# A change to a kernel

A Trainium2 kernel in raw Bass. Each change is traced through the code before it is run; then its result is given, and at the end why.

## The inputs

From the reference program:

~~~python
D_MODEL = 1024
BATCH = 1
SEQ = 512
DEPTH = 1
HEAD_DIM = 128
HEADS_PER_GROUP = 4
ATTN_GROUPS = ((128, 1), (512, 4), (2048, 16))
N_ATTN_GROUPS = len(ATTN_GROUPS)
ATTN_HEADS = HEADS_PER_GROUP * N_ATTN_GROUPS
ATTN_QK_WIDTH = ATTN_HEADS * HEAD_DIM
ATTN_OUT_WIDTH = HEADS_PER_GROUP * HEAD_DIM
BLOCK = 128
ROPE_THETA = 500000.0
ROPE_DIM = HEAD_DIM // 4
SSM_WIDTH = 512
SSM_GROUP = 16
SSM_GROUPS = SSM_WIDTH // SSM_GROUP
SSM_STATE = 64
DT_MIN = 0.001
DT_MAX = 0.1
D_FF = -(-8 * D_MODEL // (3 * 256)) * 256
PLE_DIM = 256
EPS = 1e-6
IN_WIDTH = 3 * ATTN_QK_WIDTH + SSM_WIDTH + 2 * D_MODEL
D_RNN = 1280
RNN_BLOCK = 64
N_RNN_BLOCKS = D_RNN // RNN_BLOCK
CONV_WIDTH = 4
LRU_C = 8.0
N_HEADS_MLA = 16
QK_NOPE = 64
QK_ROPE = 32
V_HEAD = 64
Q_LORA = 384
KV_LORA = 256
ROPE_THETA_2 = 10000.0
Q_BLOCK = 128
D_FF_2 = 2816
FFN_CONV = 3
D_IN = D_RNN + Q_LORA + KV_LORA + QK_ROPE + 2 * D_MODEL
_drawn_inputs = setup_inputs
def setup_inputs(seed=0):
    out = dict(first_inputs(seed))
    for name, value in second_inputs(seed + 1).items():
        if name != "x":
            out[name + "_2"] = value
    return out
def setup_inputs(seed=0):
    import zlib
    import numpy as np
    out = dict(_drawn_inputs(seed))
    spreads = {}
    factors = {'g_mix': 4.196,
     'a_re': 64.0,
     'a_im': 3.316,
     'log_dt': 3.399,
     'b_re': 4.681,
     'b_im': 4.644,
     'c_re': 4.599,
     'c_im': 4.662,
     'b_ada_2': 3.9,
     'norm1_g_2': 8.0,
     'conv_b_2': 7.179,
     'b_gate_a_2': 64.0,
     'b_gate_x_2': 59.294,
     'q_norm_g_2': 8.0,
     'w_uq_2': 2.888,
     'kv_norm_g_2': 8.0,
     'norm2_g_2': 8.0,
     'ffn_conv_b_2': 34.467,
     'final_g_2': 7.57}
    for name, (base, spread) in spreads.items():
        noise = np.random.default_rng([zlib.crc32(name.encode()), seed]).standard_normal(out[name].shape)
        drawn = base * np.exp(spread * noise) if base else spread * noise
        out[name] = __import__('jax').numpy.asarray(drawn.astype(out[name].dtype))
    for name, factor in factors.items():
        out[name] = (out[name] * factor).astype(out[name].dtype)
    return out
~~~

## The kernel

This version passes the check below. Parts that the changes do not touch are left out, as marked.

~~~python
import math
from contextlib import ExitStack
import numpy as np
import concourse.bass as bass
from concourse import mybir
F32 = mybir.dt.float32
F32R = mybir.dt.float32r
BF16 = mybir.dt.bfloat16
I32 = mybir.dt.int32
ALU = mybir.AluOpType
ACT = mybir.ActivationFunctionType
AX = mybir.AxisListType.X
ADD, SUB, MUL, MAX, MIN = ALU.add, ALU.subtract, ALU.mult, ALU.max, ALU.min
T = 512
CB = 8
W = CB * 128
NRAW, NHL = 4, 3
# ... lines 18 to 25 left out
SMALL = [("g_mix", 8), ("g_ffn", 8), ("g_final", 8), ("n1", 8), ("n2", 8), ("gf2", 8), ("b_ada", 48),
# ... lines 27 to 34 left out
NSMALL = _o
HALF, S_N1, S_N2, S_GF = 94, 32, 40, 48
ST_M, ST_D, ST_1, ST_2, ST_R1, ST_R12, ST_V2, ST_K, ST_Q, ST_N3, ST_F, ST_SP, ST_MM, ST_MD = (
    0, 48, 96, 100, 104, 108, 112, 116, 120, 124, 128, 132, 202, 218)
SHARED = {}
for _sem, _kinds in {
        "copied": "hi_a u_raw rb_sb bT ple lat grnn uv_a gmla rows_sb sel_r vn T y4 brep qn q_sb kn k_sb v_sb raw rawb raw2 rawb2 gs fin_a kr_a",
        "sigmoids": "gate gsig gb_s pg_s lru_r lru_i grnn_s gmla_s",
# ... lines 43 to 49 stand in the diff
        "roped": "ropes ropeq ropek",
        "ssm_dve": "ssm_t scan yt lam",
        "turned": "bTp vtr ptr0 ptr1 rows otr"}.items():
    for _kind in _kinds.split():
        SHARED[_kind] = _sem
class Counts:
    def __init__(self, nc, ctx):
        self.nc, self.ctx = nc, ctx
# ... lines 58 to 63 left out
    def sig(self, kind, *key, by=1):
        name = SHARED.get(kind, kind)
        n = self.total.get(name, 0) + by
        self.total[name] = n
        if (kind,) + key in self.value:
            raise ValueError(f"{kind} {key} twice")
        self.value[(kind,) + key] = n
        return self.sem(kind), by
    def at(self, kind, *key):
        if self.known is None:
            return self.sem(kind), 1
        return self.sem(kind), self.known[(kind,) + key]
    def start(self):
        self.known, self.value, self.total = self.value, {}, {}
class Dry:
# ... lines 79 to 82 left out
    tensor_tensor_scan = stream_shuffle = reciprocal = dma_start = op
X_RAW = range(51, 59)
XG, RBS = [(22, 23), (24, 25), (26, 27), (28, 29), (67, 68), (69, 70), (71, 72), (73, 74)], 66
# ... lines 86 to 99 left out
GATE = [57, 53, 77, 55, 56, 76, 59, 60, 61, 62, 58, 79, 51, 52, 75, 54]
SIG, NORMED = (43, 44), (42, 43, 44)
HS = range(34, 42)
# ... lines 103 to 113 left out
QL, KL = [(49, 50), (30, 31), (72, 73)], [(32, 33), (47, 48)]
# ... lines 115 to 121 left out
ACTS2 = [(42 + 2 * m, 43 + 2 * m) for m in range(11)]
XS = [(20, 21), (22, 23), (24, 25), (26, 27), (28, 29), (42, 43), (44, 45), (46, 47)]
XS2 = [(16, 17), (18, 19), (20, 21), (22, 23), (27, 28), (29, 30), (31, 32), (42, 43)]
OG, OT = range(0, 8), range(8, 16)
# ... lines 126 to 135 left out
def program(nc, blocks, wst, xT, pT, small, consts, pos1, pos2, cT, wadaT, bcmp, ccmp, gblk, spare, spare2, us, ys, shd, out):
    ctx = ExitStack()
    with ctx:
        def sb(name, shape, dt=F32):
            return ctx.enter_context(nc.sbuf_tensor(name, shape, dt))
        raw = sb("raw", [128, NRAW * W])
        whi = sb("whi", [128, NHL * W], F32R)
        wlo = sb("wlo", [128, NHL * W], F32R)
        sm = sb("sm", [128, NSMALL])
        ident = sb("ident", [128, 128])
        ones = sb("ones", [128, 128])
        maskb = sb("maskb", [128, 7 * 128], BF16)
        mod = sb("mod", [128, 48])
        scl = sb("scl", [128, 96])
        stat = sb("stat", [128, 240])
# ... lines 151 to 158 left out
        B = [ctx.enter_context(nc.psum_tensor(f"bank{i}", [128, 512], F32))[:, :] for i in range(8)]
        counts = Counts(nc, ctx)
        sig, at = counts.sig, counts.at
        def now(kind):
            return counts.sem(kind), counts.total[kind]
        def F(i, n=1):
            return tf[i] if n == 1 else wide[i]
        def R(i):
            return tr[i]
        def col(name, i=0, n=1):
            return sm[:, SOFF[name] + i:SOFF[name] + i + n]
        def half(ap, c):
            return ap[:, 256 * c:256 * c + 256].rearrange("p (i c) -> p i c", i=16)
        first, done = {}, {}
        def made(name, m):
            return at("blk", done[name, m])
        def chunk_at(name, m):
            return first.get((name, m), 0) // CB
        def on_pool(c):
            return first.get(("uq", 0), 10 ** 6) // CB <= c <= first.get(("pm", 2), 0) // CB or c == first.get(("up", 0), 0) // CB + 4
        def lo_at(c):
            return at("log" if on_pool(c) else "lov", c)
        M_PREV, M_DIAG, M_BLK, M_LAST, FAR = 0, 128, 256, 896, 3.0e38
        def score_parts(g, part):
            if g:
# ... lines 184 to 188 left out
        def tensor(e):
            count = [0]
            def blk(name, k, m, bank, hi, lo, start, stop):
                n = count[0]
                count[0] += 1
                c = n // CB
                if n == 0:
                    e.wait_ge(*at("lo_a"))
                elif n % CB == 0 or n == 4:
                    e.wait_ge(*lo_at(c))
                blocks[n:n + 1] = [(name, k, m[1] if type(m) is tuple else m)]
                first.setdefault((name, m), n)
                done[name, m] = n
                o = c % NHL * W + n % CB * 128
                e.matmul(bank, whi[:, o:o + 128], hi, start=start, stop=False)
                e.matmul(bank, whi[:, o:o + 128], lo, start=False, stop=False)
                e.matmul(bank, wlo[:, o:o + 128], hi, start=False, stop=stop).then_inc(*sig("blk", n))
            def proj(name, m, bank, ops, ks=None, k0=0, need=None):
                for k in range(len(ops)) if ks is None else ks:
                    if need:
                        e.wait_ge(*at("oplo", need, k))
                    hi, lo = ops[k]
                    blk(name, k0 + k, m, bank, R(hi), R(lo), k == 0, k == len(ops) - 1)
            def proj2(a, ma, ba, b, mb, bb, ops, need, k0=0):
                for k in range(len(ops)):
                    proj(a, ma, ba, ops, [k], k0, need)
                    proj(b, mb, bb, ops, [k], k0)
            def total(name, acc, bank, last=7):
                e.wait_ge(*at("acc", name, last))
                for j in range(4):
# ... lines 219 to 235 stand in the diff
            def spread(name, dg, bank):
                e.wait_ge(*at("dg", name))
                e.matmul(bank, ones[:, :], F(dg), start=True, stop=True).then_inc(*sig("rb", name))
            def turn(bank, tile, n, kind, *key):
                for c in range(n):
                    ins = e.transpose(bank[:, c * 128:(c + 1) * 128], F(tile)[:, c * 128:(c + 1) * 128], ident[:, :])
                ins.then_inc(*sig(kind, *key))
            e.wait_ge(*at("ones"))
            for _ in range(14):
                e.matmul(B[7][:, 0:128], ones[:, :], ones[:, :], start=True, stop=True)
# ... lines 246 to 258 left out
            def score(b, part):
# ... lines 260 to 266 left out
                elif b >= 3:
# ... lines 268 to 304 left out
            def ssm_b(j):
                e.wait_ge(*at("bT", j, 1))
                e.wait_ge(*at("u4", j, 3))
                for c in range(2):
                    for k in range(4):
                        ks = slice(k * 128, (k + 1) * 128)
                        ins = e.matmul(B[5 + c][:, ks], F(BT[c])[:, ks], F(U4)[:, ks], start=True, stop=True)
                ins.then_inc(*sig("bu", j))
            def ssm_c(j):
                e.wait_ge(*at("T", j, 3))
                e.wait_ge(*at("state", j))
                for k in range(4):
                    ks, o = slice(k * 128, (k + 1) * 128), 160 * k + 32
# ... lines 318 to 332 left out
            def share(h):
# ... lines 334 to 336 left out
                for g in range(3):
                    if h:
                        e.wait_ge(*at("omul", h - 1, g))
                    e.matmul(B[2 + g], R(SELR)[0:64, h * 128:(h + 1) * 128], R(SHARE[g])[0:64, :], start=True, stop=True).then_inc(*sig("bc", h, g))
# ... lines 341 to 441 left out
            def gate_rnn(i):
# ... lines 443 to 447 left out
                for c in range(2):
                    for x in range(2):
                        of, to = slice(64 * x, 64 * x + 64), slice(64 * (x ^ c), 64 * (x ^ c) + 64)
# ... lines 451 to 485 left out
            for hf in range(2):
                bs = []
                for k in range(2):
# ... lines 489 to 498 left out
                    hi, lo = KL[k]
                    for j in range(4):
                        js = slice(j * 128, (j + 1) * 128)
# ... lines 502 to 506 left out
                        e.matmul(bs[j], R(hi)[:, js], wlo[:, o:o + 512], start=False, stop=k == 1).then_inc(*sig("blk", n + j))
# ... lines 508 to 547 left out
            def mscore(h, n):
# ... lines 549 to 563 left out
                e.matmul(bk[:, 0:w], F(QM[h % 2])[K, n * 128:(n + 1) * 128], F(KM[h % 2])[K, 0:w], start=True, stop=True,
                         skip_group_check=True).then_inc(*sig("msc", h, n))
# ... lines 566 to 577 left out
            def mtimes(h, kb):
# ... lines 579 to 585 left out
                for x in (h - 1, h):
                    rows_ = slice(64 * (x % 2), 64 * (x % 2) + 64)
                    vo = x % 8 * 64
                    e.matmul(B[7][rows_, c0:512], F(VS[x // 8][kb])[:, vo:vo + 64], F(PTM[x % 2][kb])[:, c0:512],
                             start=kb == 0, stop=True, skip_group_check=True).then_inc(*sig("mpv", x, kb))
# ... lines 591 to 676 left out
            def bank2(x, *freed_by):
                e.wait_ge(*at(*freed[-4]))
                freed.append(freed_by)
                return B[x % 4]
            freed[:] = [("gmla", 7), ("mmax", 15, 1), ("mg2_ev", 0), ("mg2_ev", 1)]
            for m in range(2, 8):
                proj("pm", m, bank2(m, "mg2_ev", m), YM)
            ba, bb = bank2(0, "h_o2", 0), bank2(1, "h_o2", 1)
            proj2("out2", 0, ba, "out2", 1, bb, NN, "mg2")
            for m in range(2, 8):
                proj("out2", m, bank2(m, "h_o2", m), NN)
            ba, bb = bank2(0, "raw2", 0), bank2(1, "raw2", 1)
# ... lines 689 to 697 left out
            for hf in range(2):
                for m in range(11 * hf if hf else 1, 11 * hf + 11):
                    ba, bb = bank2(p, "cv_g", m), bank2(p + 1, "cv_u", m)
                    p += 2
                    if m == 1:
                        proj2("up", m, ba, "up", 22 + m, bb, N1, "n3")
                    else:
                        proj("up", m, ba, N1)
                        proj("up", 22 + m, bb, N1)
                ba, bb = bank2(p, "h_dn", hf, 0), bank2(p + 1, "h_dn", hf, 1)
                for k in range(11):
# ... lines 709 to 736 stand in the diff
                for c in range(ready[0], min(b // CB + 3, NCHUNK)):
                    e.wait_ge(*at("w%d" % (c % NRAW), c))
                    if c >= NHL:
                        e.wait_ge(*at("blk", CB * (c - NHL + 1) - 1))
                    e.activation(whi[:, c % NHL * W:(c % NHL + 1) * W], raw[:, c % NRAW * W:(c % NRAW + 1) * W],
                                 ACT.Copy).then_inc(*sig("hi", c))
                    ready[0] = c + 1
            def start_of(name, m):
                prep(first.get((name, m), 0))
            def square(name, k, src, acc, tmp, scale=1.0):
                if k > 2:
                    e.wait_ge(*at("acc", name, k - 2))
                e.activation(F(acc if k == 0 else tmp[k % 2]), src, ACT.Square, scale=scale).then_inc(*sig("sq", name, k))
            e.wait_ge(*at("small"))
            e.activation(F(PP)[:, 0:16], col("ldt", 0, 16), ACT.Exp).then_inc(*sig("dt"))
            e.wait_ge(*at("sp0", "w"))
            e.activation(whi[:, 0:512], raw[:, 0:512], ACT.Copy).then_inc(*sig("hi_a"))
            for k in range(9):
                if k < 8:
                    e.wait_ge(*at("io%d" % k, 0))
                    e.activation(R(XG[k][0]), F(X_RAW[k]), ACT.Copy, scale=col("g_mix", k)).then_inc(*sig("ophi", "xg", k))
                if k == 0:
                    e.wait_ge(*at("w0", 0))
                    e.activation(whi[:, 512:W], raw[:, 512:W], ACT.Copy).then_inc(*sig("hi", 0))
# ... lines 761 to 766 left out
                if k in (2, 4, 6):
                    prep(4 * k - 2 * CB)
                if k:
                    square("n1", k - 1, F(X_RAW[k - 1]), 59, (60, 61))
            prep(3 * CB)
            def halves(name, n, w, ops, k0=0):
                for k in range(k0, n):
                    e.wait_ge(*at("w", name, k))
                    e.activation(R(ops[k][0]), F(w[k % len(w)]), ACT.Copy).then_inc(*sig("ophi", name, k))
                    if name == "n1":
                        if k in (1, 3, 4, 6):
                            u_raw((0, 0, None, 1, 2, None, 3)[k])
                        elif k in (2, 5):
                            prep((k // 3 + 4) * CB)
            def u_raw(j):
                e.wait_ge(*made("in", 36 + j))
# ... lines 783 to 793 left out
            def exps(b, part):
# ... lines 795 to 797 left out
                for n, o, w in score_parts(g, part):
                    c, m = ST_D + g * 16 + n * 4 + h, ST_M + g * 16 + n * 4 + h
                    ins = e.activation(F(PR[part])[:, o:o + w], B[2 + part][:, o:o + w], ACT.Exp, scale=-1.0,
                                       bias=stat[:, m:m + 1], accum_out=stat[:, c:c + 1])
                ins.then_inc(*sig("p", b, part))
            def gate(j):
                e.wait_ge(*made("in", 40 + j))
# ... lines 805 to 811 left out
            def attn_hi(h):
                e.wait_ge(*at("at_sum", h))
                e.activation(R(AT[h][0]), F(O[0][h]), ACT.Copy).then_inc(*sig("ophi", "at", h))
# ... lines 815 to 833 left out
            for a in range(17):
# ... lines 835 to 849 left out
                if 1 <= a <= 12:
                    d = DIL[b % 3]
                    e.wait_ge(*made("in", 24 + b % 3 * 4 + b // 3))
# ... lines 853 to 857 left out
                if a == 14:
                    for g in range(3):
                        e.wait_ge(*at("rel", g))
                        e.activation(F(ROWS[0][g])[0:4, :], F(ROWS[0][g])[0:4, :], ACT.Exp, scale=-1.0).then_inc(*sig("rex", g))
                if a == 16:
                    attn_hi(2)
                if a < 12:
                    d = DIL[a % 3]
                    start_of("in", 12 + m0)
                    e.wait_ge(*made("in", m0))
# ... lines 868 to 881 left out
                if a == 14:
                    e.wait_ge(*at("selp"))
                    e.activation(R(SELR)[0:64, :], F(SELP)[0:64, :], ACT.Copy).then_inc(*sig("sel_r"))
# ... lines 885 to 888 left out
                if a < 12:
                    start_of("in", 24 + m0)
                    e.wait_ge(*made("in", 12 + m0))
# ... lines 892 to 927 left out
            for m in range(2, 8):
                start_of("ap", m)
                if m == 2:
# ... lines 931 to 934 left out
                    for y in range(4):
                        e.wait_ge(*at("gelu", y))
                        e.activation(R(Y_OP[y][0]), F(U[y]), ACT.Copy).then_inc(*sig("ophi", "y", y))
# ... lines 938 to 1033 left out
            def lru_sigmoids(i):
# ... lines 1035 to 1037 left out
                for x in range(2):
                    to, of = slice(64 * x, 64 * x + 64), slice(64 - 64 * x, 128 - 64 * x)
# ... lines 1040 to 1052 left out
            for m in range(2, 24):
# ... lines 1054 to 1064 left out
                if m >= 17:
# ... lines 1066 to 1069 left out
                    e.wait_ge(*made("in2", 16 + i))
# ... lines 1071 to 1087 left out
                if m == 19:
                    for k in range(2):
                        e.wait_ge(*at("w", "kl", k))
                        e.activation(R(KL[k][0]), F(LAT[3 + k]), ACT.Copy).then_inc(*sig("ophi", "kl", k))
                if m == 20:
                    for k in range(3):
                        e.wait_ge(*at("w", "ql", k))
                        e.activation(R(QL[k][0]), F(LAT[k]), ACT.Copy).then_inc(*sig("ophi", "ql", k))
                if m == 21:
                    e.wait_ge(*at("kr"))
                    e.activation(F(KM[0])[64:96, :], F(KR)[64:96, :], ACT.Copy, scale=SC2)
                    e.activation(F(KM[1])[0:32, :], F(KR)[0:32, :], ACT.Copy, scale=SC2).then_inc(*sig("kr_a"))
# ... lines 1100 to 1102 left out
            e.wait_ge(*made("in2", 23))
# ... lines 1104 to 1106 left out
            for hf in range(2):
                prep(first.get(("uv", hf), 0))
                for j in range(4):
                    e.wait_ge(*made("uv", (hf, j)))
# ... lines 1111 to 1119 left out
            def pair(x, to, bank, kind, scale):
# ... lines 1121 to 1123 left out
                e.activation(F(to[x % 2])[rows_, :], bank[rows_, :], ACT.Copy, scale=scale).then_inc(*sig(kind, x))
            def q_copy(h):
                e.wait_ge(*made("uq", h // 2))
                pair(h, QM, B[0], "mq", 1.0)
            def k_copy(h):
                e.wait_ge(*made("uk", h // 2))
                pair(h, KM, B[1], "km", SC2)
            def mexp(h, n):
# ... lines 1132 to 1134 left out
                e.activation(prob(h, n), prob(h, n), ACT.Exp, scale=-1.0, bias=stat[:, ST_MM + z + n:ST_MM + z + n + 1],
                             accum_out=stat[:, ST_MD + z + n:ST_MD + z + n + 1]).then_inc(*sig("mexp", h, n))
# ... lines 1137 to 1146 left out
            def fill(n):
                f0 = fills[0]
                fills[0] += n
                for m in range(8):
                    if f0 < 8 * m + 8 <= f0 + n:
                        e.wait_ge(*made("in2", 24 + m))
                        e.activation(F(GMLA[m]), B[2], ACT.Copy).then_inc(*sig("gmla", m))
            def ym_hi(j):
                e.wait_ge(*at("mpv", 2 * j + 1, 3))
                e.activation(R(YM[j][0]), B[7], ACT.Copy).then_inc(*sig("ophi", "ym", j))
# ... lines 1157 to 1199 left out
            for m in range(8):
# ... lines 1201 to 1204 left out
                if m:
                    e.wait_ge(*at("mg2", m - 1))
                    e.activation(R(NN[m - 1][0]), F(GMLA[m - 1]), ACT.Copy).then_inc(*sig("ophi", "mg2", m - 1))
            prep(first.get(("out2", 0), 0))
            e.wait_ge(*at("mg2", 7))
            e.activation(R(NN[7][0]), F(GMLA[7]), ACT.Copy).then_inc(*sig("ophi", "mg2", 7))
            prep(first.get(("out2", 0), 0) + 8)
            for m in range(8):
                if m >= 2:
                    start_of("out2", m)
                e.wait_ge(*at("h_o2", m))
                square("n3", m, F(HS[m]), 24, (25, 26))
                e.activation(R(XS2[m][0]), F(HS[m]), ACT.Copy, scale=scl[:, S_N2 + m:S_N2 + m + 1]).then_inc(*sig("ophi", "xs2", m))
            prep(first.get(("up", 0), 0) + 16)
            for k in range(8):
                e.wait_ge(*at("w", "n3", k))
                e.activation(R(N1[k][0]), F(CU[k % 3]), ACT.Identity, bias=mod[:, 24 + k:25 + k]).then_inc(*sig("ophi", "n3", k))
                if k == 7:
                    prep(first.get(("up", 0), 0) + 24)
            for i in range(2):
                e.wait_ge(*made("up", 22 * i))
                e.activation(F(70 + i), B[i], ACT.Copy).then_inc(*sig("raw2", i))
            prep(first.get(("up", 0), 0) + 24)
            for i in range(2):
                e.wait_ge(*at("rawn2", i))
                e.activation(F(70 + i), F(70 + i), ACT.Identity, bias=stat[:, 237 + i:238 + i]).then_inc(*sig("rawb2", i))
            p = 0
            for hf in range(2):
                for m in range(11 * hf, 11 * hf + 11):
                    if m:
                        prep(first.get(("up", m), 0) + (8 if m < 4 else 0))
                    if m % 11:
                        e.wait_ge(*at("ua", m - 1))
                        e.activation(R(ACTS2[(m - 1) % 11][0]), F(CG[(m - 1) % 3]), ACT.Copy).then_inc(*sig("ophi", "ua", m - 1))
                    if m:
                        e.wait_ge(*made("up", m))
# ... lines 1241 to 1244 left out
                    e.activation(F(CG[m % 3]), B[p % 4] if m else F(70), ACT.Identity, bias=col("fcb", m), scale=col("fcw", 88 + m)).then_inc(
# ... lines 1246 to 1250 left out
                    if m:
                        e.wait_ge(*made("up", 22 + m))
                    else:
                        e.wait_ge(*at("rawb2", 1))
                    e.activation(F(CU[m % 3]), B[(p + 1) % 4] if m else F(71), ACT.Identity, bias=col("fcb", 22 + m),
                                 scale=col("fcw", 110 + m)).then_inc(*sig("cv1", m))
                    p += 2
                m = 11 * hf + 10
                prep(first.get(("dn", (hf, 0)), 0))
                e.wait_ge(*at("ua", m))
                e.activation(R(ACTS2[10][0]), F(CG[m % 3]), ACT.Copy).then_inc(*sig("ophi", "ua", m))
                prep(first.get(("dn", (hf, 0)), 0) + 16)
                p += 8
                for m in range(8):
                    if m >= 2:
                        start_of("dn", (hf, m))
# ... lines 1267 to 1282 stand in the diff
                for c in range(ready[0], min(b // CB + 3, NCHUNK)):
                    ready[0] = c + 1
                    if not on_pool(c):
                        h = c % NHL * W
                        e.wait_ge(*at("hi", c))
                        e.tensor_tensor(wlo[:, h:h + W], raw[:, c % NRAW * W:(c % NRAW + 1) * W], whi[:, h:h + W].bitcast(F32),
                                        SUB).then_inc(*sig("lov", c))
            def start_of(name, m):
# ... lines 1291 to 1294 left out
            def add_up(name, k, acc, tmp):
                e.wait_ge(*at("sq", name, k))
                if k > 1:
                    e.wait_ge(*at("acc", name, k - 1))
                e.tensor_tensor(F(acc), F(acc), F(tmp[k % 2]), ADD).then_inc(*sig("acc", name, k))
            def variance(name, bank, width, so):
                e.wait_ge(*at("tot", name))
                e.tensor_scalar(stat[:, so:so + 4], bank[:, 0:4], 1.0 / width, 1e-6, MUL, ADD).then_inc(*sig("var", name))
            def diagonal(name, so, tile):
                e.wait_ge(*at("rstd", name))
                e.tensor_tensor(F(tile).rearrange("p (j c) -> p j c", j=4), ident[:, :].unsqueeze(1).to_broadcast([128, 4, 128]),
                                stat[:, so:so + 4].unsqueeze(2).to_broadcast([128, 4, 128]), MUL).then_inc(*sig("dg", name))
            def low(name, k, src, hi, lo):
                e.wait_ge(*at("ophi", name, k))
                e.tensor_tensor(R(lo), src, R(hi).bitcast(F32), SUB).then_inc(*sig("oplo", name, k))
            def scaled(name, n, src, g, rb, w, ops, ahead=()):
                e.wait_ge(*at("rb", name))
                for k in range(n + 1):
# ... lines 1313 to 1319 left out
                    if k in ahead:
                        prep((ahead.index(k) + 4) * CB)
            def modulated(name, rb, w, ops, so, sh, ahead):
                for k in range(9):
# ... lines 1324 to 1328 left out
                    if k:
                        hi, lo = ops[k - 1]
                        e.wait_ge(*at("ophi", name, k - 1))
                        e.scalar_tensor_tensor(out=R(lo), in0=F(w[(k - 1) % 3]), scalar=mod[:, sh + k - 1:sh + k],
                                               in1=R(hi).bitcast(F32), op0=ADD, op1=SUB).then_inc(*sig("oplo", name, k - 1))
                prep(ahead)
            def sincos(kind, src, tmp):
# ... lines 1336 to 1343 left out
                e.tensor_scalar(tmp, tmp, PI_IN, -PI_IN, MIN, MAX).then_inc(*sig(kind, 1))
            e.memset(ones[:, :], 1.0).then_inc(*sig("ones"))
            e.memset(scl[:, HALF + 1:HALF + 2], 1e-6)
            e.memset(scl[:, HALF:HALF + 1], -0.5).then_inc(*sig("half"))
            pv = [F(PP)[:, 16 * i:16 * i + 16] for i in range(32)]
            dt, x_, e_, ang, tmp, sn, cs, mag, bre, bim, nr, den, zre, zim, u1, u2, _, _, nxt_r, nxt_i, mag4 = pv[:21]
# ... lines 1350 to 1352 left out
            e.tensor_tensor(wlo[:, 0:512], raw[:, 0:512], whi[:, 0:512].bitcast(F32), SUB).then_inc(*sig("lo_a"))
            for k in range(8):
                hi, lo = XG[k]
# ... lines 1356 to 1358 left out
                if k == 0:
                    e.wait_ge(*at("hi", 0))
                    e.tensor_tensor(wlo[:, 512:W], raw[:, 512:W], whi[:, 512:W].bitcast(F32), SUB).then_inc(*sig("lov", 0))
# ... lines 1362 to 1383 left out
            e.wait_ge(*at("ident"))
# ... lines 1385 to 1598 left out
            for m in range(8):
# ... lines 1600 to 1603 left out
                s, gs = F(SIG[m % 2]), F(GATE[8 + m])
# ... lines 1605 to 1619 left out
                e.tensor_tensor(F(HS[m]), F(HS[m]), B[m % 4], ADD).then_inc(*sig("h_out", m))
# ... lines 1621 to 1659 left out
            def ada(m):
# ... lines 1661 to 1666 left out
                to = F(PART)[:, m:m + 1] if m < 48 else stat[:, 187 + m:188 + m]
# ... lines 1668 to 1708 left out
                    e.tensor_tensor(F(HS[m]), F(HS[m]), B[(p + m) % 4], ADD).then_inc(*sig("h_fd", hf, m))
# ... lines 1710 to 1725 left out
            def raw_lo(name, k, ops, so):
                hi, lo = ops[k]
# ... lines 1728 to 1740 left out
                e.tensor_tensor(F(HS[m]), F(HS[m]), s, ADD).then_inc(*sig("h_pg", m))
# ... lines 1742 to 1745 left out
            e.scalar_tensor_tensor(out=F(52), in0=F(72), scalar=1e-6, in1=F(52), op0=MUL, op1=ADD).then_inc(*sig("acc", "r12", 8))
# ... lines 1747 to 1773 left out
            def x2(k):
# ... lines 1775 to 1868 left out
            def pr_out(m):
# ... lines 1870 to 1872 left out
                e.wait_ge(*made("pr", m))
# ... lines 1874 to 1877 left out
            def rope4(g):
                bank = B[0 if g else 2]
                e.wait_ge(*made("ur", g))
# ... lines 1881 to 1886 left out
            def mrope(h):
                to = slice(64, 96) if h % 2 == 0 else slice(0, 32)
# ... lines 1889 to 1892 left out
                e.tensor_tensor(F(QM[h % 2])[to, :], F(RM[0])[of, :], F(RM[1])[of, :], ADD).then_inc(*sig("mrope", h))
            def mmax(h, n):
# ... lines 1895 to 1905 left out
                e.tensor_tensor_reduce(prob(h, n), bk[:, 0:w], maskb[:, M_LAST - w:M_LAST], -1.0, FAR, ADD, MIN,
                                       stat[:, c:c + 1]).then_inc(*sig("mmax", h, n))
            def mnorm(h, n):
# ... lines 1909 to 1911 left out
                e.tensor_scalar(prob(h, n), prob(h, n), stat[:, c:c + 1], None, MUL).then_inc(*sig("mnorm", h, n))
# ... lines 1913 to 1956 left out
            for m in range(8):
# ... lines 1958 to 1961 left out
                e.wait_ge(*made("pm", m))
# ... lines 1963 to 1971 left out
            for m in range(8):
# ... lines 1973 to 1979 left out
                e.wait_ge(*made("out2", m))
                e.scalar_tensor_tensor(out=F(HS[m]), in0=B[m % 4], scalar=mod[:, 16 + m:17 + m], in1=F(HS[m]), op0=MUL,
                                       op1=ADD).then_inc(*sig("h_o2", m))
# ... lines 1983 to 1994 left out
            def conv2(t, bk, mt):
                then(e.scalar_tensor_tensor(out=F(t)[:, 1:512], in0=bk[:, 0:511], scalar=col("fcw", 44 + mt), in1=F(t)[:, 1:512],
                                            op0=MUL, op1=ADD))
                return e.scalar_tensor_tensor(out=F(t)[:, 2:512], in0=bk[:, 0:510], scalar=col("fcw", mt), in1=F(t)[:, 2:512],
                                              op0=MUL, op1=ADD)
            p = 0
            for hf in range(2):
                for m in range(11 * hf, 11 * hf + 11):
                    if m:
                        prep(first.get(("up", m), 0) + (8 if m < 4 else 0))
                    if m % 11:
                        low("ua", m - 1, F(CG[(m - 1) % 3]), *ACTS2[(m - 1) % 11])
# ... lines 2007 to 2014 left out
                    e.tensor_tensor(F(CG[m % 3]), F(CG[m % 3]), F(CU[m % 3]), MUL).then_inc(*sig("ua", m))
                    p += 2
                m = 11 * hf + 10
                prep(first.get(("dn", (hf, 0)), 0))
                low("ua", m, F(CG[m % 3]), *ACTS2[10])
                prep(first.get(("dn", (hf, 0)), 0) + 16)
                for m in range(8):
                    if m >= 2:
# ... lines 2023 to 2038 stand in the diff
                for c in range(ready[0], min(b // CB + 3, NCHUNK)):
                    ready[0] = c + 1
                    if on_pool(c):
                        h = c % NHL * W
                        e.wait_ge(*at("hi", c))
                        e.tensor_tensor(wlo[:, h:h + W], raw[:, c % NRAW * W:(c % NRAW + 1) * W], whi[:, h:h + W].bitcast(F32),
                                        SUB).then_inc(*sig("log", c))
            def start_of(name, m):
                prep(first.get((name, m), 0))
            def root(name, so):
                e.wait_ge(*at("var", name))
                st = stat[:, so:so + 4]
                e.tensor_tensor(st, st, scl[:, HALF:HALF + 1].to_broadcast([128, 4]), ALU.pow).then_inc(*sig("rstd", name))
# ... lines 2052 to 2063 left out
            def square():
                e.tensor_tensor(u1, cur_r, cur_r, MUL)
                e.tensor_tensor(u2, cur_i, cur_i, MUL)
                then(e.tensor_tensor(nxt, cur_r, cur_i, MUL))
                e.tensor_tensor(cur_r, u1, u2, SUB)
                then(e.tensor_tensor(cur_i, nxt, nxt, ADD))
# ... lines 2070 to 2163 left out
            def rotation(j):
# ... lines 2165 to 2184 left out
                e.memset(scl[:, 17:18], 0.0).then_inc(*sig("rot", j))
# ... lines 2186 to 2197 left out
            e.memset(R(SHARE[2])[0:64, :].bitcast(F32), 0.0).then_inc(*sig("share0"))
# ... lines 2199 to 2222 left out
        def sync(e):
            ready = [0]
            def chunks(n):
                for c in range(ready[0], min(n, NCHUNK)):
                    ready[0] = c + 1
                    if c >= NRAW:
                        e.wait_ge(*lo_at(c - NRAW))
                    e.dma_start(raw[:, c % NRAW * W:(c % NRAW + 1) * W], wst[c]).then_inc(*sig("w%d" % (c % NRAW), c, by=16))
# ... lines 2231 to 2234 left out
            for k in range(8):
                e.dma_start(F(X_RAW[k]), xT[k]).then_inc(*sig("io%d" % k, 0, by=16))
                if k == 0:
                    e.dma_start(raw[:, 512:W], wst[0][:, 512:W]).then_inc(*sig("w0", 0, by=16))
# ... lines 2239 to 2241 left out
            e.dma_start(ident[:, :], consts[:, 0:128]).then_inc(*sig("ident", by=16))
# ... lines 2243 to 2248 left out
            def load_shift(x, so):
                e.wait_ge(*at("mod") if x == 0 else at("ada", 49))
                e.dma_start(shd[x], mod[:, so:so + 8]).then_inc(*sig("shd", x, by=16))
# ... lines 2252 to 2287 left out
            for k in range(8):
                e.dma_start(F(HS[k]), xT[k]).then_inc(*sig("h%d" % k, 0, by=16))
            until("pp", 0)
            e.wait_ge(*made("ga", 7))
# ... lines 2292 to 2295 left out
            for m in range(51):
                if m >= 3:
# ... lines 2298 to 2300 left out
                    elif u < 26:
                        until("fd", (0, max(u - 18, 0)))
                    elif u < 45:
# ... lines 2304 to 2316 left out
            e.wait_ge(*made("fd", (1, 7)))
            for i in range(5):
                e.dma_start(F(GW[i]), gblk[i]).then_inc(*sig("gw", i, by=16))
            for k in range(8):
                until("in2", 3 + k)
                e.wait_ge(*at("x2", k))
                e.dma_start(spare[k], F(HS[k])).then_inc(*sig("h%d" % k, 1, by=16))
# ... lines 2324 to 2329 left out
            e.wait_ge(*made("in2", 31))
            for m in range(5):
                e.wait_ge(*at("sp%d" % m, 0))
                e.dma_start(F(GR2[m]), spare2[m]).then_inc(*sig("sp%d" % m, 1, by=16))
            e.wait_ge(*at("msc", 15, 0))
            for m in range(5, 8):
                e.wait_ge(*at("sp%d" % m, 0))
                e.dma_start(F(GR2[m]), spare2[m]).then_inc(*sig("sp%d" % m, 1, by=16))
            e.wait_ge(*at("mpv", 15, 3))
            for k in range(8):
# ... lines 2340 to 2346 stand in the diff
                    e.wait_ge(*at("fin_a", k - 4))
                e.dma_start(out[k % 4][:, k // 4 * 512:k // 4 * 512 + 512], F(OT[k])).then_inc(*sig("io%d" % k, 1, by=16))
            for k in range(8):
                e.wait_ge(*at("io%d" % k, 1))
        dry = Dry()
        for engine in (tensor, scalar, vector, gpsimd, sync):
            engine(dry)
        counts.start()
# ... lines 2355 to 2373 left out
def lay_out(x):
# ... lines 2375 to 2378 left out
    parts = dict(
        g_mix=columns(x["g_mix"], 8), g_ffn=columns(x["g_ffn"], 8), g_final=columns(x["g_final"], 8),
        n1=columns(x["norm1_g_2"], 8), n2=columns(x["norm2_g_2"], 8), gf2=columns(x["final_g_2"], 8),
# ... lines 2382 to 2441 left out
def kernel(**inputs):
# ... lines 2443 to 2455 left out
    blocks = []
    program(nc, blocks, wst, spare=spare, spare2=spare2, us=us, ys=ys, shd=shd, out=out, **args)
# ... lines 2458 to 2461 left out
~~~

## The check

Each version is built for the chip and then run in the instruction-level simulator with its race detector on. The run must end, and the outputs must be finite and agree with the reference within bounds. A version can fail by a data race, a semaphore race, a deadlock, NaN or inf, wrong values, a read of memory that it has not written, or a refusal by the build. The simulator fills memory that was never written with NaN and refuses most reads of bytes that still belong to an earlier tile.

## Change 1, to the kernel above

~~~diff
--- before.py
+++ after.py
@@ -43,7 +43,7 @@
         "tables": "dt sin cos lru_z cr gelu rex",
         "lru_act": "lru_t lru_e lru_q root",
         "angles": "lo_a ang ang1 ang2 rel wts lru_a mod pow bpad masks",
-        "residual": "h_out h_fd h_pg h_o2 h_dn x2 inv fin",
+        "residual": "h_out h_fd h_pg h_o2 h_dn x2 inv fin hd7 gs7",
         "gated": "ap ga_ev mg fu_ev pr_ev mg2_ev mg2 ua",
         "lru_dve": "rawn rawn2 lru_m lru_b mrot lru_xv lru_h conv krsh kr kr_set",
         "ssm_pool": "u rot bz bl cp state pow share0", "lru_pool": "lru_ix",
@@ -219,17 +219,16 @@
                     ins = e.matmul(bank[:, j:j + 1], F(acc)[:, j * 128:(j + 1) * 128], ones[:, 0:1], start=True, stop=True,
                                    skip_group_check=True)
                 ins.then_inc(*sig("tot", name))
-            def total2(name, acc, bank):
-                e.wait_ge(*at("acc", name, 6))
-                for j in range(4):
-                    e.matmul(bank[:, j:j + 1], F(acc)[:, j * 128:(j + 1) * 128], ones[:, 0:1], start=j == 0, stop=False,
-                             skip_group_check=True)
-            def total3(name, tmp, bank):
-                e.wait_ge(*at("sq", name, 7))
-                for j in range(4):
-                    ins = e.matmul(bank[:, j:j + 1], F(tmp)[:, j * 128:(j + 1) * 128], ones[:, 0:1], start=False, stop=True,
-                                   skip_group_check=True)
-                ins.then_inc(*sig("tot", name))
+            def half_total(t, bank):
+                e.wait_ge(*at("acc", "fin", 6))
+                for x in range(2):
+                    e.matmul(bank[:, x:x + 1], F(64)[:, 256 * t + 128 * x:256 * t + 128 * x + 128], ones[:, 0:1], start=x == 0,
+                             stop=False, skip_group_check=True)
+                e.wait_ge(*at("sq", "fin", 7, t))
+                for x in range(2):
+                    ins = e.matmul(bank[:, x:x + 1], F(66)[:, 256 * t + 128 * x:256 * t + 128 * x + 128], ones[:, 0:1],
+                                   start=False, stop=True, skip_group_check=True)
+                ins.then_inc(*sig("tot", "fin", t))
             def busy(bank, n):
                 for _ in range(n):
                     e.matmul(bank[:, 128:256], ones[:, :], ones[:, :], start=True, stop=True)
@@ -709,28 +708,65 @@
                     e.wait_ge(*at("oplo", "ua", 11 * hf + k))
                     proj("dn", (hf, 0), ba, ACTS2, [k], 11 * hf)
                     proj("dn", (hf, 1), bb, ACTS2, [k], 11 * hf)
-                for m in range(2, 8):
+                for m in range(2, 8 - hf):
                     proj("dn", (hf, m), bank2(p + m, "h_dn", hf, m), ACTS2, k0=11 * hf)
                 p += 8
-            def out_turn(half_, js, ms):
-                for j in js:
-                    if half_ and ms[0] == 4:
+            n0, last_bank = count[0], bank2(p - 1, "hd7", 1)
+            count[0] += 11
+            def last(t, ks):
+                to = last_bank[:, 256 * t:256 * t + 256]
+                for k in ks:
+                    n = n0 + k
+                    if t == 0:
+                        if n % CB == 0:
+                            e.wait_ge(*lo_at(n // CB))
+                        blocks[n:n + 1] = [("dn", 11 + k, 7)]
+                        first.setdefault(("dn", (1, 7)), n)
+                    o = n // CB % NHL * W + n % CB * 128
+                    hi, lo = (R(x)[:, 256 * t:256 * t + 256] for x in ACTS2[k])
+                    e.matmul(to, whi[:, o:o + 128], hi, start=k == 0, stop=False, skip_group_check=True)
+                    e.matmul(to, whi[:, o:o + 128], lo, start=False, stop=False, skip_group_check=True)
+                    ins = e.matmul(to, wlo[:, o:o + 128], hi, start=False, stop=k == 10, skip_group_check=True)
+                    if k == 10:
+                        ins.then_inc(*sig("dn7", t))
+            def out_turn(half_, j, ms):
+                if half_ and ms[0] == 4:
+                    if j < 3:
                         e.wait_ge(*at("h_dn", 1, 4 + j))
-                        if j == 0:
-                            e.wait_ge(*at("root", "fin"))
-                    for m in ms:
+                    else:
+                        e.wait_ge(*at("hd7", 1))
+                for m in ms:
+                    if m < 7:
                         e.wait_ge(*at("gs", m))
-                        ins = e.transpose(B[(0 if half_ else 4) + j][:, m % 4 * 128:m % 4 * 128 + 128],
-                                          F(OG[m])[:, j * 128:(j + 1) * 128], ident[:, :])
-                    if ms[-1] % 4 == 3:
-                        ins.then_inc(*sig("otr", half_, j))
-            sums_at = B[0][:, 508:512]
-            e.wait_ge(*at("h_dn", 1, 4))
-            total2("fin", 64, sums_at)
-            out_turn(0, range(4), [0, 1])
-            total3("fin", 66, sums_at)
-            out_turn(0, range(4), [2, 3])
-            out_turn(1, range(4), [4, 5, 6, 7])
+                    else:
+                        e.wait_ge(*at("gs7", j // 2))
+                    ins = e.transpose(B[(0 if half_ else 4) + j][:, m % 4 * 128:m % 4 * 128 + 128],
+                                      F(OG[m])[:, j * 128:(j + 1) * 128], ident[:, :])
+                if ms[-1] % 4 == 3:
+                    ins.then_inc(*sig("otr", half_, j))
+            last(0, range(11))
+            last(1, [0, 1])
+            out_turn(0, 0, [0, 1, 2, 3])
+            out_turn(0, 1, [0, 1, 2, 3])
+            last(1, [2, 3])
+            out_turn(1, 0, [4, 5, 6])
+            out_turn(1, 1, [4, 5, 6])
+            last(1, [4])
+            half_total(0, B[6])
+            last(1, [5, 6])
+            out_turn(1, 0, [7])
+            out_turn(1, 1, [7])
+            out_turn(0, 3, [0, 1, 2, 3])
+            last(1, [7, 8])
+            e.wait_ge(*at("root", "fin", 0))
+            out_turn(0, 2, [0, 1, 2, 3])
+            last(1, [9, 10])
+            out_turn(1, 2, [4, 5, 6])
+            e.wait_ge(*at("fin", 0))
+            half_total(1, B[4])
+            out_turn(1, 3, [4, 5, 6])
+            out_turn(1, 2, [7])
+            out_turn(1, 3, [7])
         def scalar(e):
             ready = [0]
             def prep(b):
@@ -1267,16 +1303,22 @@
                     if hf:
                         if m == 0:
                             e.activation(stat[:, 234:235], scl[:, HALF + 1:HALF + 2], ACT.Sqrt)
-                        e.wait_ge(*at("h_dn", 1, m))
-                        square("fin", m, F(HS[m]), 64, (65, 66))
-                        e.activation(F(OG[m]), F(HS[m]), ACT.Copy, scale=col("gf2", m)).then_inc(*sig("gs", m))
-            st = stat[:, ST_F:ST_F + 4]
-            e.wait_ge(*at("tot", "fin"))
-            e.activation(st, B[0][:, 508:512], ACT.Sqrt, scale=1.0 / 1024, bias=scl[:, HALF + 1:HALF + 2]).then_inc(*sig("root", "fin"))
-            e.wait_ge(*at("inv", "fin"))
-            for j in range(4):
-                e.wait_ge(*at("otr", 1, j))
-                e.activation(F(OT[4 + j]), B[j], ACT.Copy, scale=stat[:, ST_F + j:ST_F + j + 1]).then_inc(*sig("fin_a", j))
+                        if m < 7:
+                            e.wait_ge(*at("h_dn", 1, m))
+                            square("fin", m, F(HS[m]), 64, (65, 66))
+                            e.activation(F(OG[m]), F(HS[m]), ACT.Copy, scale=col("gf2", m)).then_inc(*sig("gs", m))
+            e.wait_ge(*at("acc", "fin", 5))
+            for t in range(2):
+                cols = slice(256 * t, 256 * t + 256)
+                e.wait_ge(*at("hd7", t))
+                e.activation(F(66)[:, cols], F(HS[7])[:, cols], ACT.Square).then_inc(*sig("sq", "fin", 7, t))
+                e.wait_ge(*at("tot", "fin", t))
+                e.activation(stat[:, ST_F + 2 * t:ST_F + 2 * t + 2], B[4 if t else 6][:, 0:2], ACT.Sqrt, scale=1.0 / 1024,
+                             bias=scl[:, HALF + 1:HALF + 2]).then_inc(*sig("root", "fin", t))
+                e.wait_ge(*at("inv", "fin", t))
+                for j in (2 * t, 2 * t + 1):
+                    e.wait_ge(*at("otr", 1, j))
+                    e.activation(F(OT[4 + j]), B[j], ACT.Copy, scale=stat[:, ST_F + j:ST_F + j + 1]).then_inc(*sig("fin_a", j))
         def vector(e):
             ready = [0]
             def prep(b):
@@ -2023,16 +2065,25 @@
                         start_of("dn", (hf, m))
                     if hf and m >= 2:
                         add_up("fin", m - 1, 64, (65, 66))
-                    e.wait_ge(*made("dn", (hf, m)))
-                    e.scalar_tensor_tensor(out=F(HS[m]), in0=B[(p + m) % 4], scalar=mod[:, 40 + m:41 + m], in1=F(HS[m]), op0=MUL,
-                                           op1=ADD).then_inc(*sig("h_dn", hf, m))
+                    if not hf or m < 7:
+                        e.wait_ge(*made("dn", (hf, m)))
+                        e.scalar_tensor_tensor(out=F(HS[m]), in0=B[(p + m) % 4], scalar=mod[:, 40 + m:41 + m], in1=F(HS[m]),
+                                               op0=MUL, op1=ADD).then_inc(*sig("h_dn", hf, m))
                 p += 8
-            e.wait_ge(*at("root", "fin"))
-            e.reciprocal(stat[:, ST_F:ST_F + 4], stat[:, ST_F:ST_F + 4]).then_inc(*sig("inv", "fin"))
-            e.wait_ge(*at("inv", "fin"))
-            for j in range(4):
-                e.wait_ge(*at("otr", 0, j))
-                e.tensor_scalar(F(OT[j]), B[4 + j], stat[:, ST_F + j:ST_F + j + 1], None, MUL).then_inc(*sig("fin", j))
+            for t in range(2):
+                cols = slice(256 * t, 256 * t + 256)
+                e.wait_ge(*at("dn7", t))
+                e.scalar_tensor_tensor(out=F(HS[7])[:, cols], in0=B[(p - 1) % 4][:, cols], scalar=mod[:, 47:48],
+                                       in1=F(HS[7])[:, cols], op0=MUL, op1=ADD).then_inc(*sig("hd7", t))
+                e.wait_ge(*at("hd7", t))
+                e.tensor_scalar(F(OG[7])[:, cols], F(HS[7])[:, cols], col("gf2", 7), None, MUL).then_inc(*sig("gs7", t))
+                root_at = stat[:, ST_F + 2 * t:ST_F + 2 * t + 2]
+                e.wait_ge(*at("root", "fin", t))
+                e.reciprocal(root_at, root_at).then_inc(*sig("inv", "fin", t))
+                e.wait_ge(*at("inv", "fin", t))
+                for j in (2 * t, 2 * t + 1):
+                    e.wait_ge(*at("otr", 0, j))
+                    e.tensor_scalar(F(OT[j]), B[4 + j], stat[:, ST_F + j:ST_F + j + 1], None, MUL).then_inc(*sig("fin", j))
         def gpsimd(e):
             ready = [0]
             def prep(b):
@@ -2340,7 +2391,7 @@
                 e.wait_ge(*at("h%d" % k, 1))
                 e.dma_start(F(HS[k]), spare[k]).then_inc(*sig("h%d" % k, 2, by=16))
             chunks(NCHUNK)
-            for k in (0, 1, 4, 2, 5, 3, 6, 7):
+            for k in (0, 4, 1, 5, 2, 6, 3, 7):
                 if k < 4:
                     e.wait_ge(*at("fin", k))
                 else:
~~~

### Trace

1. The hunks, in order.
 - SHARED: `hd7` and `gs7` join "residual". `dn7` is a new semaphore of its own.
 - Tensor helpers: `total2`/`total3` become `half_total(t, bank)`, reading tiles 64 and 66 into two columns.
 - Tensor tail: dn block row 7 of hf 1 leaves `proj` and becomes `last(t, ks)` on 256-column halves of one bank. `out_turn` takes a single j, and its calls are interleaved.
 - Scalar: m = 7 moves to a t loop (square into 66, Sqrt into stat, copies to OT[4..7]).
 - Vector: m = 7 moves to a t loop (`hd7`, `gs7`, reciprocal, `fin`).
 - Sync: a new output order.

2. Which bank holds row 7? On scalar, p runs 22, then +8 = 30, then +22 = 52 at the second dn, and 60 after it. Vector reads `B[(p - 1) % 4]` = B[59 % 4] = B[3], and tensor calls `bank2(p - 1, "hd7", 1)`, also B[3]. The last entries of `freed` are h_dn (1,3), (1,4), (1,5), (1,6), so `freed[-4]` is (1,3), the previous user of B[3]. The reuse is ordered.

3. Weight slots. Row 7 holds 11 blocks, n0..n0+10, which touch at most three chunks, and NHL is 3. Could a chunk be overwritten before t = 1 rereads it? `prep` stops at NCHUNK, and these are the last blocks, so nothing follows. Scalar's largest wait is `at("blk", CB * (c - NHL + 1) - 1)` with c = NCHUNK-1, index 8*NCHUNK-25, at most total-18. That lies below n0 = total-11, so the missing `blk` increments are never waited for there. `lo_at` is waited at each chunk start during t = 0, and t = 1 follows on the same queue. A first block inside an earlier chunk had its wait already.

4. Layout and preparation. `blocks[n:n+1] = [("dn", 11 + k, 7)]` equals what `blk` recorded (k0+k, m[1]). `first.setdefault(("dn", (1, 7)), n)` keeps n0, so `start_of("dn", (1, 7))` reaches chunk n0//8+2, which covers n0+10. The printed `made("dn", (hf, m))` is guarded by `not hf or m < 7`. Further uses in left-out lines cannot be judged.

5. Written-bits. `last(0, ...)` accumulates B[3] columns 0:256 through k = 10. `last(1, [0, 1])` then starts with start=True, which clears bits over the whole bank. By the Trainium skill's PSUM page the data stays, and t = 0 adds nothing more, so its sums survive. The t = 1 group opens in B[3] and continues through [2,3], [4], [5,6], [7,8], [9,10]. The interleaved work writes B[4], B[5], B[0], B[1], B[6], B[7] and B[6] again, never B[3]. The sum is intact.

6. `half_total(0, B[6])`: x = 0 clears the bits and overwrites column 0; x = 1 finds a clear bit in column 1 and overwrites; the next two add tile 66. It waits on `acc fin 6` and `sq fin 7 0`. B[6] is next written by `out_turn(0, 2, ...)`, preceded by `root fin 0`, which signals scalar's read. `half_total(1, B[4])` is preceded by `fin 0`, vector's read of B[4]. Nothing writes B[4] afterwards.

7. Tile 66 and the sums. Square 5 used 66 (5 % 2 = 1). Scalar waits on `acc fin 5` before writing 66, and vector's `add_up` still runs k = 1..6 because it stands outside the m < 7 guard. Scalar's t = 1 half of 66 is disjoint from the t = 0 half that tensor reads. Every column of 66 is written before its matmul.

8. Transposes. The first pass over j = 0, 1, 2 waits on h_dn (1,4), (1,5), (1,6), the last uses of B[0], B[1], B[2]. j = 3 waits on `hd7 1`, vector's last read of B[3]. The [7] parts wait on `gs7` j//2, whose 256-column half holds that j. `otr` is signalled for [0..3] and for [7], not for [4,5,6], so each key occurs once. OG[7] is now written by vector after its `hd7` wait; its earlier scalar write is gone.

9. Can the waits close a cycle? Tensor gives dn7 0; vector gives hd7 0 and gs7 0; scalar gives sq 7 0; tensor gives tot 0; scalar gives root 0; vector gives inv 0. Vector's otr (0,0) and (0,1) come before tensor's first root wait. Scalar's otr (1,0) and (1,1) need gs7 0 and what stands before them on tensor's queue, up to sq 7 0. Tensor then gives otr (0,3), otr (0,2) and dn7 1; its `fin 0` wait needs root 0 and otr (0,0), both earlier. For t = 1, hd7 1, sq, tot, root and inv follow, and (1,2), (1,3) need hd7 1, gs7 1 and what stands before them on tensor's queue, up to `fin 0` and sq 7 1. No cycle. Output order 0,4,1,5,2,6,3,7 follows production.

10. Semaphores. hd7, gs7, inv, fin and h_dn are all incremented by vector, so "residual" rises on one queue. `dn7` reaches 1 and 2 from tensor only. The total semaphore count cannot be formed from the printed lines; growth is one.

11. Operands. stat columns 128:130 and 130:132 are separate per t, the reciprocal waits on `root`, and its readers wait on `inv`. The 256-wide fp32r halves match tile layouts, and vector's HS[7] operation has one PSUM input.

12. Same-bank access. After dn7 0, vector reads B[3] columns 0:256 while tensor may be writing columns 256:512 for `last(1, [0, 1])`. No wait separates them. The skill's PSUM page calls two engines on one bank and quadrant a collision even at disjoint columns. The bytes themselves never overlap, and value dependencies are ordered. Whether this check flags disjoint columns is not settled by the printed lines. A hint exists: `busy` writes columns 128:256 of a bank, clear of the totals in 0:4 that `variance` reads, a shape useful when both share a bank; no call of it is printed.

13. Weighing. Slots, chain order, accumulation, keys and waits all close. The riskiest new access is the half-bank read in step 12. Byte disjointness and the `dn7` wait cover its data, but no line covers the bank rule. A pass is forecast narrowly, with a bank conflict as the main alternative.

Verdict before the run: it passes the check (chance of passing: 57 in 100).

### Result

The version failed with a data race.

~~~text
PsumBankConflict: PSUM bank conflict (core 0): DVE READ(bank3) and the earlier PE WRITE(bank3) both use PSUM bank 3, partitions 0-31, and nothing orders them: the earlier instruction is PE instruction #7620 and engine DVE is only synchronized with PE instructions through #7601.
Prior Instruction I-8865 :  PE Matmult out=[dt.float32@bank3_set+256:[[512, 128], [1, 256]]] in=[dt.float32r@tiler49_set+256:[[512, 128], [1, 256]], dt.float32r@whi_set+1536:[[3072, 128], [1, 128]]] start_tensor_calc=False stop_tensor_calc=False tile_size=(128, 128) tile_position=(0, 0) 
Current Instruction I-14571 : DVE TensorScalarPtr wait:S[s_dn7]>=1 out=[dt.float32@tile41_set:[[512, 128], [1, 256]]] in=[dt.float32@bank3_set:[[512, 128], [1, 256]], dt.float32@mod_set+47:[[48, 128], [1, 1]], dt.float32@tile41_set:[[512, 128], [1, 256]]] op0=AluOpType.mult reverse0=False op1=AluOpType.add reverse1=False apply_transpose=False is_tensor_scalar_addr=False is_scalar_tensor_tensor=True is_tensor_tensor_scan=False negate_second_output=False  update:S[s_residual]++1
~~~

## Trying a fix

Step 12 found it: DVE's `hd7` 0 reads bank3 while PE writes columns 256:512. After `dn7` 0 (#7601) come six matmuls and eight transposes; #7620, tile49, is k = 3's second matmul in `last(1, [2, 3])`. Tensor needs `hd7` 0 before any `last(1, ...)`.

~~~diff
--- before.py
+++ after.py
@@ -746,8 +746,8 @@
                     ins.then_inc(*sig("otr", half_, j))
             last(0, range(11))
-            last(1, [0, 1])
             out_turn(0, 0, [0, 1, 2, 3])
             out_turn(0, 1, [0, 1, 2, 3])
-            last(1, [2, 3])
+            e.wait_ge(*at("hd7", 0))
+            last(1, range(4))
             out_turn(1, 0, [4, 5, 6])
             out_turn(1, 1, [4, 5, 6])
~~~

Vector's first read of bank 3 now ends before the second half opens there, and its second read follows `dn7` 1, the last write. `hd7` 0 needs only `dn7` 0 and earlier work, so no cycle forms. The eight transposes still fill the gap. Of the other reuses in the tail, banks 0 to 2 are guarded by `h_dn` (1,4) to (1,6), B[6] by `root` 0, B[4] by `fin` 0 and bank 3's transposes by `hd7` 1. No semaphore or count is added; a fault hidden in left-out lines remains the main risk. Chance of passing: 89 in 100.

The patched version passed the check.

The run confirms that the wait on `hd7` 0 removes the conflict and that no other fault shows; the patched version was not run on a chip. It is a cure: the matmuls for columns 256:512 start once vector has read 0:256. It gives up their overlap with that read; the eight transposes may still overlap it. A separate bank for t = 1 would also keep this pair apart, provided that bank's other uses were ordered against it. "`dn7` 1, the last write" is false: `out_turn(1, 3, ...)` writes bank 3 after `hd7` 1.

## Why change 1 failed

The rule that decides the case comes from the message and from the Trainium skill's PSUM page: two engines on one bank and quadrant must be ordered, even at disjoint columns. Before the change, `proj` finished the whole bank before vector's `made("dn", (hf, m))` let it read.

The fault matters on a chip too: for such an overlap the page reports `PSUM_COLLISION`, status 1004, and mostly wrong data for the colliding reader.

The trace in hindsight. Step 12 had the pair and the rule, then set them aside: "Whether this check flags disjoint columns is not settled by the printed lines." The text of the check names a data race but does not mention PSUM banks. The PSUM page, however, gives disjoint columns of one bank as a measured collision. With no wait that held the t = 1 matmuls back, that made a failure the better forecast.

The hint drawn from `busy` had no support. No call of it is printed, and a helper that writes columns 128:256 shows nothing about two engines being allowed in one bank.

Step 5 asked whether the t = 0 sums survive the bit clear and whether the interleaved work writes B[3], not who reads the bank during the second chain. Step 13 then ranked "Byte disjointness" as cover for the data, which the page contradicts, because a colliding read mostly returns wrong values. The patched version differs at this place by one wait and the order of the calls.

To carry over. When a change splits one PSUM bank by columns so that one half is read early, check that no other engine can access the same bank and quadrants during that read, be it a matmul for the other half or anything else, because collisions go by bank and quadrant and not by bytes.
